# A change to a kernel

A Trainium2 kernel in Tile. Each change is traced through the code before it is run; then its result is given, and at the end why.

## The inputs

From the reference program:

~~~python
D_MODEL = 1024
BATCH = 1
SEQ = 512
DEPTH = 1
GRID_W = 64
CTX_LEN = 256
CHUNK = 128
RET_HEADS = 4
RET_DK = 128
RET_DV = 128
ML_HEADS = 4
ML_DH = 128
RET_W = RET_HEADS * RET_DK
RET_VW = RET_HEADS * RET_DV
ML_W = ML_HEADS * ML_DH
N_ML_GATES = 4 * ML_HEADS
FFN_HIDDEN = -((-8 * D_MODEL) // (3 * 256)) * 256
ROPE_BASE = 10000.0
EPS = 1e-6
IN_WIDTHS = (RET_W, RET_W, RET_VW, RET_VW, ML_W, ML_W, ML_W, ML_W, N_ML_GATES, D_MODEL, D_MODEL)
IN_COLS = sum(IN_WIDTHS)
DEPTH_2 = 4
N_MIXERS = 3
N_A = (DEPTH_2 + 2) // 3
N_B = (DEPTH_2 + 1) // 3
N_C = DEPTH_2 // 3
NORM_EPS = 1e-6
Q_BLOCK = 128
NEG_INF = -1e30
MOD_GAIN = 0.5
A_HEADS = 8
A_Q_RANK = 512
A_KV_RANK = 256
A_NOPE = 128
A_ROPE = 64
A_VDIM = 128
A_WIDTH = A_HEADS * A_VDIM
A_IN = A_Q_RANK + A_KV_RANK + A_ROPE + A_WIDTH
B_HEADS = 16
B_KV_HEADS = 4
B_GROUP = B_HEADS // B_KV_HEADS
B_HDIM = 64
B_WINDOW = 128
B_BLOCK = 128
B_WIDTH = B_HEADS * B_HDIM
B_KVW = B_KV_HEADS * B_HDIM
C_WIDTH = D_MODEL
def setup_inputs(seed=0):
    out = dict(first_inputs(seed))
    for name, value in second_inputs(seed + 1).items():
        if name != "x":
            out[name + "_2"] = value
    return out
def setup_inputs(seed=0):
    import zlib
    import numpy as np
    out = dict(_drawn_inputs(seed))
    spreads = {}
    factors = {'norm1_gain': 5.105,
     'norm2_gain': 8.0,
     'g_pre_2': 7.23,
     'g_post_2': 8.0,
     'a_g_q_2': 8.0,
     'a_g_kv_2': 8.0,
     'b_sink_2': 8.0,
     'c_conv_b_2': 5.258,
     'c_f_freq_2': 8.0}
    for name, (base, spread) in spreads.items():
        noise = np.random.default_rng([zlib.crc32(name.encode()), seed]).standard_normal(out[name].shape)
        drawn = base * np.exp(spread * noise) if base else spread * noise
        out[name] = __import__('jax').numpy.asarray(drawn.astype(out[name].dtype))
    for name, factor in factors.items():
        out[name] = (out[name] * factor).astype(out[name].dtype)
    return out
~~~

## The kernel

This version passes the check below. Parts that the changes do not touch are left out, as marked.

~~~python
import math
from contextlib import ExitStack
from itertools import islice
import numpy as np
import concourse.bass as bass
import concourse.tile as tile
from concourse import mybir
F32 = mybir.dt.float32
F32R = mybir.dt.float32r
AF = mybir.ActivationFunctionType
ALU = mybir.AluOpType
AX = mybir.AxisListType
PSUM = bass.MemoryType.PSUM
DRAM = bass.MemoryType.DRAM
D = 1024
N = 512
NC = 256
KT = D // 128
FFN = 2816
# ... lines 20 to 39 left out
    cols = (t % 64).astype(np.float32)
    out = []
    for width, dup in ((128, 1), (64, 2)):
# ... lines 43 to 51 left out
def host_constants():
    p = np.arange(128)[:, None]
    ident = np.eye(128, dtype=np.float32)
    rc, rs, ac, as_ = _rope_tables()
# ... lines 56 to 64 left out
    first = {"rc": rc, "rs": rs, "tpos": np.ascontiguousarray(tpos), "dist": dist}
    second = {"ac": ac, "as": as_}
    return {"parts": parts, "first": first, "second": second}
def conv_constants():
# ... lines 69 to 102 left out
    lo, hi = math.log(1e-2) / 1.5, math.log(1e-2) / 0.3
# ... lines 104 to 106 left out
def pack(parts):
    off, cols, o = {}, [], 0
# ... lines 109 to 117 left out
def mix(*items):
    live = [[g, n, 0] for g, n in items if g is not None]
    while live:
        x = min(live, key=lambda x: x[2] / x[1])
        try:
            next(x[0])
        except StopIteration:
            live.remove(x)
            continue
        x[2] += 1
        yield
def weave(*items):
    for _ in mix(*items):
        pass
def chain(*gens):
    for g in gens:
        yield from g
LATE = "g_pre_2"
class HL:
    def __init__(self, hi, lo):
        self.hi, self.lo = hi, lo
    def __getitem__(self, key):
# ... lines 140 to 148 stand in the diff
        self.late.append(sq)
# ... lines 150 to 174 stand in the diff
    def __init__(self, tc, I, coff, dbg=None):
        self.tc, self.nc, self.I, self.coff = tc, tc.nc, I, coff
        self.dbg = dbg or {}
        self.st = ExitStack()
    def pool(self, name, bufs=1, space=None, st=None):
        kw = {"space": space} if space is not None else {}
        return (st or self.st).enter_context(self.tc.tile_pool(name=name, bufs=bufs, **kw))
    def dump(self, name, ap):
        if name in self.dbg:
            for k, t in enumerate(ap):
                self.nc.sync.dma_start(self.dbg[name][:, k, :], t)
    def setup(self):
        nc, I = self.nc, self.I
# ... lines 188 to 194 left out
        self.bp = self.pool("big", BIG)
        self.sp = self.pool("small", 4)
# ... lines 197 to 199 left out
        self.xd = self.dp.tile([KT, 128, N], F32, name="xd")
        self.cd = self.dp.tile([KT, 128, NC], F32, name="cd")
        self.gd = [self.dp.tile([KT, 128, n], F32, name="gd" + str(n)) for n in (N, NC)]
        self.od = [self.dp.tile([KT, 128, n], F32, name="od" + str(n)) for n in (N, NC)]
# ... lines 204 to 209 left out
        self.ident = self.c["ident"]
        self.ones1 = self.cp.tile([128, 1], F32, name="ones1")
# ... lines 212 to 214 left out
        self.eps = self.cp.tile([128, 1], F32, name="eps")
# ... lines 216 to 262 left out
    def col(self, name, r0, n=1):
        o = self.po[name] + r0
        return self.pc[:, o:o + n]
    def mm(self):
        return self.pp.tile([128, 512], F32, tag="mm", name="mm")
    def mm2(self):
        return self.p2.tile([128, 1024], F32, tag="mm2", name="mm2")
    def t(self, n=512, dt=F32):
# ... lines 271 to 283 stand in the diff
        if n == 512:
            return [self.b() for _ in range(kt)]
        out = []
        for k in range(0, kt, 2):
            p = self.b()
            out += [p[:, 0:256], p[:, 256:512]]
        return out[:kt]
    def split(self, dst, src):
        self.nc.scalar.copy(dst.hi, src)
        self.nc.vector.tensor_tensor(dst.lo, src, dst.hi.bitcast(F32), ALU.subtract)
    def wload(self, W, r0, kt, c0, n):
        raw = self.wr.tile([128, 1024], F32, tag="raw", name="raw")[:, :kt * n].rearrange("p (k c) -> p k c", k=kt)
        self.nc.sync.dma_start(raw, W[r0:r0 + 128 * kt, c0:c0 + n].rearrange("(k p) c -> p k c", p=128))
        return raw
    def wslot(self, kt, n):
        h, l = (self.wh.tile([128, 1024], F32R, tag=x, name=x)[:, :kt * n].rearrange("p (k c) -> p k c", k=kt)
                for x in ("whi", "wlo"))
        return HL(h, l)
    def wm(self, W, r0, kt, c0, n=128):
# ... lines 303 to 314 stand in the diff
        nc = self.nc
        n = len(pairs)
        for i, (l, r) in enumerate(pairs):
            nc.tensor.matmul(ps, l.hi, r.hi, start=start and i == 0, stop=False)
            nc.tensor.matmul(ps, l.hi, r.lo, start=False, stop=False)
            nc.tensor.matmul(ps, l.lo, r.hi, start=False, stop=stop and i == n - 1)
    def proj(self, w, act, n, c0=0, m=128):
        ps = self.mm()[:m, :n]
        self.mac(ps, [(x[:, c0:c0 + m], a) for x, a in zip(w, act)])
# ... lines 324 to 329 stand in the diff
        tm = []
        for j in range(nt):
            a, b = self.b(), self.b()
            for h, t in enumerate((a, b)):
                nc.sync.dma_start(t, src[128 * j:128 * j + 128, 512 * h:512 * h + 512])
            tm.append((a, b))
        yield
        for k in range(KT):
            ps = self.mm()
            for j in range(nt):
                nc.tensor.transpose(ps[:, 128 * j:128 * j + 128], tm[j][k // 4][:, 128 * (k % 4):128 * (k % 4) + 128], self.ident)
            (nc.scalar.copy if k % 2 else nc.vector.tensor_copy)(dst[k], ps[:, :n])
            yield
    def mod(self, W, w0, cond, bias, dst_x, dst_c):
        nc = self.nc
        acc = self.ap.tile([128, 256], F32, tag="acc", name="acc")
        for k2 in range(0, KT, 2):
            ps = self.mm()[:, :256]
            for k in (k2, k2 + 1):
                raw = self.wload(W, 128 * k, 1, w0, 1024)
# ... lines 350 to 366 left out
    def mod_stream(self):
# ... lines 368 to 374 left out
        for l in range(4):
            v = [self.c2.tile([128, 2, 8], F32, name=f"mod{l}{i}") for i in range(5)]
            self.mo[l] = (v[3], v[0], v[4])
            for i in range(3):
# ... lines 379 to 381 left out
                for j in range(2 if both else 1):
                    if i == 1:
                        nc.vector.scalar_tensor_tensor(v[3][:, j, :], v[1][:, j, :], 1.0, self.col("g_pre_2", 8 * l, 8), ALU.add, ALU.mult)
                    if i == 2:
                        nc.vector.tensor_tensor(v[4][:, j, :], v[2][:, j, :], self.col("g_post_2", 8 * l, 8), ALU.mult)
                self.have.add(6 + 3 * l + i)
                yield
    def mods(self, n):
        return islice(self.stream, n), n
    def need(self, i):
# ... lines 392 to 398 stand in the diff
    def rstd1(self, x):
        r = Rms(self, N, DH, 1, None)
        r.add(x)
        return r
    def apply(self, x, bc, n, G, S, dst, kt):
        nc = self.nc
        for k in range(kt):
            t = self.t(n)
            nc.vector.scalar_tensor_tensor(t, x[k], G[:, k:k + 1], bc, ALU.mult, ALU.mult)
            d = dst[k]
            if S is None:
                self.split(d, t)
            else:
                nc.scalar.activation(d.hi, t, AF.Identity, bias=S[:, k:k + 1])
                nc.vector.scalar_tensor_tensor(d.lo, t, S[:, k:k + 1], d.hi.bitcast(F32), ALU.add, ALU.subtract)
            yield
    def norm_apply(self, *a):
        for _ in self.apply(*a):
            pass
    def hl(self, pool, shape, tag):
        return HL(pool.tile(shape, F32R, tag=tag + "h", name=tag + "h"), pool.tile(shape, F32R, tag=tag + "l", name=tag + "l"))
# ... lines 420 to 423 left out
        nc.scalar.activation(a, a, AF.Exp, scale=-1.0)
# ... lines 425 to 434 left out
    def first_block(self):
        nc, I = self.nc, self.I
        st = ExitStack()
        c1 = mp = self.pool("c1", 1, st=st)
        C, X = self.actf(KT, NC), self.actf(KT, N)
        first = self.rows(False, nc.sync)
# ... lines 441 to 447 left out
        late = self.rows(True, nc.gpsimd)
# ... lines 449 to 455 left out
        def spill():
# ... lines 457 to 460 left out
        mv = self.mv
# ... lines 462 to 481 left out
        W = I["w_in"][0]
# ... lines 483 to 583 left out
            nc.vector.scalar_tensor_tensor(sw, sw, scale, cf["rs"], ALU.mult, ALU.mult)
# ... lines 585 to 660 left out
                    nc.vector.tensor_tensor(sw, sw, cf["rs"], ALU.mult)
# ... lines 662 to 687 left out
        def ret_chain(pair):
            o = out[pair, False]
            for u in range(2):
# ... lines 691 to 708 left out
                S = yield from scores(o.K[u], o.q[u])
# ... lines 710 to 737 left out
        def ml_chain(pair):
            o = out[pair, True]
            for u in range(2):
                h = 2 * pair + u
                S = yield from scores(o.K[u], o.q[u])
                zs = []
                for d in range(2):
# ... lines 745 to 763 left out
                    for n, i in enumerate(range(4) if d == 0 else range(3, -1, -1)):
                        bias = cw[:, 2 + i, r:r + 1]
                        dd = self.t()
                        sl = slice(128 * i, 128 * i + 128)
                        nc.scalar.activation(dd[:, sl], dg[:, sl], AF.Exp, bias=bias)
                        w = slice(128 * i, N) if d == 0 else slice(0, 128 * i + 128)
                        rest = slice(128 * i + 128, N) if d == 0 else slice(0, 128 * i)
# ... lines 771 to 773 left out
                        P = HL(self.t(dt=F32R), self.t(dt=F32R))[:, w]
# ... lines 775 to 812 left out
        merged = self.acts(KT, N)
        def merge():
            for k in range(KT):
                if k >= nbg:
                    yield from bgate(k)
                a, b = sg.pop((k, 4112)), sg.pop((k, 5136))
                for t, nm, y in ((a, "w_ret_up", yret), (b, "w_ml_up", yml)):
                    nc.vector.tensor_tensor(t, self.proj(self.wm(I[nm][0], 0, 4, 128 * k), y, N), t, ALU.mult)
                    yield
                nc.vector.tensor_tensor(a, a, b, ALU.add)
                self.split(merged[k], a)
        weave((merge(), 22), self.mods(4))
# ... lines 825 to 869 stand in the diff
        nc.gpsimd.dma_start(self.sink, I["b_sink_2"].rearrange("a h -> (a h)").partition_broadcast(128))
        self.swm = self.c2.tile([128, 384], F32R, name="swm")
        zz = self.t(384)
        nc.vector.memset(zz, 0.0)
# ... lines 874 to 880 stand in the diff
        self.cs = {}
# ... lines 882 to 964 stand in the diff
            self.nc.scalar.copy(sw[a:a + 32, :], ps[a + 32:a + 64, :])
            self.nc.scalar.copy(sw[a + 32:a + 64, :], ps[a:a + 32, :])
# ... lines 967 to 982 left out
        ps = self.mm()
# ... lines 984 to 986 left out
    def softmax(self, S, P, rd, scale, sink=None):
# ... lines 988 to 994 left out
        nc.scalar.activation(P, S, AF.Exp, bias=s[:, 1:2], scale=scale, accum_out=s[:, 2:3])
# ... lines 996 to 999 left out
    def transposed(self, blocks):
        ps = self.mm()
        for i, b in enumerate(blocks):
            self.nc.tensor.transpose(ps[:, 128 * i:128 * i + 128], b, self.ident)
        n = 128 * len(blocks)
        d = HL(self.t(n, F32R), self.t(n, F32R))
        self.split(d, ps[:, :n])
# ... lines 1007 to 1020 stand in the diff
            if len(late) > lag:
                second()
                yield
        while late:
            second()
            yield
    def mla(self, j, ctx_out, bg):
        nc, I = self.nc, self.I
        W, Wq, Wkv = I["a_w_in_2"][j], I["a_w_q_2"][j], I["a_w_kv_2"][j]
        scale = 192 ** -0.5
        ns = (N, NC)
        kv32 = [self.actf(2, N), self.actf(2, NC)]
        q32 = [None, None]
        qn = [None, None]
        kvn = [self.acts(2, N), self.acts(2, NC)]
# ... lines 1036 to 1048 stand in the diff
                    nc.scalar.copy(q32[i][c], ps)
                    rq[i].add(q32[i][c])
                    if c == 3:
                        qn[i] = self.acts(4, n)
                        self.norm_apply(q32[i], rq[i].rstd(), n, self.col("a_g_q_2", 4 * j, 4), None, qn[i], 4)
                elif c < 6:
                    nc.scalar.copy(kv32[i][c - 4], ps)
                    rkv[i].add(kv32[i][c - 4])
                    if c == 5:
                        self.norm_apply(kv32[i], rkv[i].rstd(), n, self.col("a_g_kv_2", 2 * j, 2), None, kvn[i], 2)
                elif c == 6:
                    self.split(kr[i], self.rope64(ps) if i == 0 else ps)
                else:
                    t = self.t(n)
                    nc.scalar.activation(t, ps, AF.Silu)
# ... lines 1064 to 1072 stand in the diff
                return [t[:, k, :] for k in range(KT)]
            return f
        order = [4, 5, 6] + list(range(7, 15)) + [0, 1, 2, 3]
        weave((self.stream_tiles([(load(c), use(c, 0), use(c, 1) if ctx_out or c in (4, 5, 6) else None) for c in order], WB - 2), 30), bg)
        H = {}
        def prep(hp):
            vp = self.wslot(2, 256)
            for u in range(2):
                raw = self.wload(Wkv, 0, 2, 512 * hp + 256 * u, 256)
# ... lines 1082 to 1091 left out
            V = []
            for i, t0 in ((1, 0), (0, 0), (0, 2)):
                ps = self.mm()
                for u in range(2):
                    self.proj_t(kvn[i], 128 * (t0 + u), vp, ps[:, 256 * u:256 * u + 256])
                d = self.bhl()
                self.split(d, ps)
                V += [d[:, 0:256], d[:, 256:512]]
                yield
# ... lines 1101 to 1109 stand in the diff
                t = self.wslot(4, 128)
                self.split(rp[:, :, 64 * u:64 * u + 64], raw[:, :, 128:192])
                self.split(t, raw[:, :, 0:128])
                o = H[2 * hp + u]
                o.update(q=[], qs=[x[u] if x else None for x in qs])
                for i, n in ((0, N), (1, NC))[:2 if ctx_out else 1]:
                    q = self.bhl(n)
# ... lines 1117 to 1119 left out
            rp = [rp[:, k, :] for k in range(4)]
# ... lines 1121 to 1124 left out
        def stageA(h, i):
            o = H[h]
            n = (N, NC)[i]
            o["P", i], o["rd", i] = [], self.sp.tile([128, 4], F32, tag="rd", name="rd")
            for qt in range(n // 128):
                sl = slice(128 * qt, 128 * qt + 128)
# ... lines 1131 to 1135 left out
                    nc.tensor.matmul(dst, o["qs"][i][:, sl], kr[x].hi, start=False, stop=False)
                    nc.tensor.matmul(dst, o["qs"][i][:, sl], kr[x].lo, start=False, stop=True)
                tot = 768 if i == 0 else 256
                P = self.P(tot)
# ... lines 1140 to 1162 left out
        for h in range(8):
            two = ctx_out
# ... lines 1165 to 1171 left out
    def swa(self, bg):
        nc, I = self.nc, self.I
        W = I["b_w_in_2"][0]
        scale = 64 ** -0.5
        ns = (N, NC)
# ... lines 1177 to 1179 left out
        V, ks, gq, gs = [], {}, {}, {}
        def vproj():
            wv = self.wv(W, 1280)
            for i, t0 in ((0, 0), (0, 2), (1, 0)):
                ps = self.mm()
                for u in range(2):
                    self.proj_t(self.h[i], 128 * (t0 + u), wv, ps[:, 256 * u:256 * u + 256])
                d = self.bhl()
                self.split(d, ps)
# ... lines 1189 to 1197 stand in the diff
                    r = self.t(n)
                    nc.scalar.copy(r, ps)
                for v in range(2):
                    a, b = slice(64 * v, 64 * v + 64), slice(64 - 64 * v, 128 - 64 * v)
                    hi, lo = ks[i, g + v] = self.bhl(n).both()
                    nc.scalar.copy(hi[a, :], r[a, :])
                    nc.vector.tensor_tensor(lo[a, :], r[a, :], hi[a, :].bitcast(F32), ALU.subtract)
                    nc.scalar.copy(hi[b, :], hi[a, :].bitcast(F32))
# ... lines 1206 to 1233 stand in the diff
                                          for u in range(2)], 0)
        U = {}
        def stageA(g, i, qt):
            sl = slice(128 * qt, 128 * qt + 128)
# ... lines 1238 to 1241 left out
            for v in range(4):
# ... lines 1243 to 1252 left out
                P = self.P(nb + 256)
# ... lines 1254 to 1258 left out
        def stageB(g, i, qt):
            Ps, rd, blocks, sl = U.pop((g, i, qt))
# ... lines 1261 to 1292 left out
    def filter_setup(self):
        nc, I = self.nc, self.I
# ... lines 1295 to 1323 left out
        for z, n in zip(zs, (N, NC)):
            ps = self.mm()
            nc.tensor.matmul(ps[0:64, :n], w1, z, start=True, stop=True)
            h = sine(ps[0:64, :n], n, sm[:, 3:4])
            yield
# ... lines 1329 to 1335 stand in the diff
            yield
    def filters(self):
        ahead = None
        for x in ((0, 0), (0, 1), (1, 0), (1, 1), None):
            head = self.filter_head(*x) if x else None
# ... lines 1341 to 1343 left out
            ahead = x and (*x, *head)
    def filter_head(self, cg, o):
        nc, I = self.nc, self.I
# ... lines 1347 to 1349 left out
        nc.sync.dma_start(wb, W3[:, 2048 + 1024 * o + 512 * cg:2048 + 1024 * o + 512 * cg + 512])
        dl = self.b()
# ... lines 1352 to 1358 stand in the diff
            nc.vector.tensor_tensor(l[0:64, :], t, w[0:64, :].bitcast(F32), ALU.subtract)
            nc.scalar.copy(w[64:128, :], w[0:64, :].bitcast(F32))
            ws.append((w, l[0:64, :]))
        return dl, ws
    def filter_unit(self, cg, o, dl, ws):
        nc, I = self.nc, self.I
        for i, nt in ((0, 2), (1, 1)):
# ... lines 1366 to 1410 left out
    def hyena(self, bg):
        nc, I = self.nc, self.I
        W = I["c_w_in_2"][0]
        ns = (N, NC)
        F, G = [], []
        def tables():
# ... lines 1417 to 1421 left out
            for lst, nm in ((F, "k_dftc"), (G, "k_idftc")):
                a = self.b()
                nc.sync.dma_start(a, I[nm])
                lst.append(a)
        def table(lst, i, s, kt, m, w):
            if i == 0:
                return lst[s][:, 256 * kt + m:256 * kt + m + w]
            return lst[4][:, 128 * s + m:128 * s + m + w]
# ... lines 1430 to 1439 stand in the diff
                    nc.scalar.activation(t, ps, AF.Silu)
                    g = U[c, i, 2][u]
                    nc.vector.tensor_tensor(g, g, t, ALU.mult)
                    return
                d = U[c, i, q][u]
                nc.scalar.activation(d, ps, AF.Identity, scale=self.col("c_conv_w_2", 24 + r), bias=self.col("c_conv_b_2", r))
                nc.vector.scalar_tensor_tensor(d[:, 1:n], ps[:, 0:n - 1], self.col("c_conv_w_2", r), d[:, 1:n], ALU.mult, ALU.add)
# ... lines 1447 to 1453 stand in the diff
            half, nt = n // 2, n // 256
            z = U.pop((c, i, 0))
            for o in range(2):
                gx = U.pop((c, i, 1 + o))
# ... lines 1458 to 1476 left out
                for jt in range(nt):
                    kk = self.wr.tile([128, 1024], F32, tag="raw", name="raw")
                    nc.sync.dma_start(kk, self.ks[i][o, jt, c])
                    ps2 = self.mm2()
                    for par in range(2):
# ... lines 1482 to 1487 left out
                        m1, m2, y = self.t(), self.t(), self.P(512)
# ... lines 1489 to 1497 left out
                for u in range(2):
# ... lines 1499 to 1511 left out
                    if o:
                        nc.sync.dma_start(self.od[i][2 * c + u], gx[u])
                    yield
                z = gx
        weave((dense(0, WB - 2), 16))
        tables()
# ... lines 1518 to 1538 stand in the diff
            elif l == 1:
# ... lines 1540 to 1564 stand in the diff
    from concourse.bass_utils import run_bass_kernel_spmd
    nc = bacc.Bacc("TRN2", target_bir_lowering=False, num_devices=1)
    arrays = {n: np.ascontiguousarray(v) for n, v in inputs.items()}
    coff = {}
    for n, p in host_constants().items():
# ... lines 1570 to 1573 left out
    I = {n[3:-5]: nc.dram_tensor(n, v.shape, mybir.dt.from_np(v.dtype), kind="ExternalInput").ap() for n, v in arrays.items()}
# ... lines 1575 to 1579 left out
~~~

## The check

Each version is built for the chip and then run in the instruction-level simulator with its race detector on. The run must end, and the outputs must be finite and agree with the reference within bounds. A version can fail by a data race, a semaphore race, a deadlock, NaN or inf, wrong values, a read of memory that it has not written, or a refusal by the build. The simulator fills memory that was never written with NaN and refuses most reads of bytes that still belong to an earlier tile. Tile gives a tile its slot at its first write; tiles of one tag take their slots in the order in which the code first writes them, while other ready work may be reordered; a deadlock over slots is found when the kernel is built.

## Change 1, to the kernel above

~~~diff
--- before.py
+++ after.py
@@ -140,9 +140,16 @@
         return HL(self.hi[key], self.lo[key])
     def both(self):
         return self.hi, self.lo
+class Bank:
+    def __init__(self, ps):
+        self.ps, self.o = ps, 0
+    def take(self, n):
+        self.o += n
+        return self.ps[:, self.o - n:self.o]
 class Rms:
-    def __init__(self, k, n, width, count, ps):
-        self.k, self.n, self.width, self.count, self.ps, self.i, self.late = k, n, width, count, ps, 0, []
+    def __init__(self, k, n, width, count, bank):
+        self.k, self.n, self.width, self.count, self.i, self.late = k, n, width, count, 0, []
+        self.cols = bank and bank.take(count * n // 128)
     def add(self, x):
         sq = self.k.t(self.n)
         self.k.nc.scalar.activation(sq, x, AF.Square)
@@ -150,25 +157,22 @@
         while len(self.late) > RL:
             self.sum(self.late.pop(0))
     def sum(self, sq):
-        nc, n = self.k.nc, self.n
+        for j in range(self.n // 128):
+            c = self.count * j + self.i
+            self.k.nc.tensor.matmul(self.cols[:, c:c + 1], sq[:, 128 * j:128 * j + 128], self.k.ones1, start=True, stop=True)
         self.i += 1
-        for j in range(n // 128):
-            def add(start=False):
-                return nc.tensor.matmul(self.ps[:, j:j + 1], sq[:, 128 * j:128 * j + 128], self.k.ones1, start=start,
-                                        stop=self.i == self.count and j == n // 128 - 1)
-            if self.i == 1 and j == 0:
-                self.first = add(True)
-            else:
-                with self.k.tc.issue_after(self.first.ins):
-                    add()
     def rstd(self):
         nc, nt = self.k.nc, self.n // 128
-        if self.ps is None:
-            self.ps = self.k.mm()
+        if self.cols is None:
+            self.cols = Bank(self.k.mm()).take(self.count * nt)
         while self.late:
             self.sum(self.late.pop(0))
-        s = self.k.sp.tile([128, 8], F32, tag="rs", name="rs")
-        nc.scalar.activation(s[:, :nt], self.ps[:, :nt], AF.Sqrt, bias=self.k.eps, scale=1.0 / self.width)
+        s = self.k.sp.tile([128, 12], F32, tag="rs", name="rs")
+        v = self.cols
+        if self.count > 1:
+            v = s[:, 8:8 + nt]
+            nc.vector.tensor_reduce(v, self.cols.rearrange("p (j i) -> p j i", i=self.count), AX.X, ALU.add)
+        nc.scalar.activation(s[:, :nt], v, AF.Sqrt, bias=self.k.eps, scale=1.0 / self.width)
         nc.vector.reciprocal(s[:, 4:4 + nt], s[:, :nt])
         return self.k.over_columns([s[:, 4 + j:5 + j] for j in range(nt)], 128)
 class Kern:
@@ -271,13 +275,13 @@
         return self.tp.tile([128, 512], dt, tag="t", name="t")[:, :n]
     def P(self, n=512, dt=F32):
         return self.Pp.tile([128, 768], dt, tag="P", name="P")[:, :n]
-    def b(self, dt=F32):
-        return self.bp.tile([128, 512], dt, tag="b", name="b")
+    def b(self, n=512, dt=F32):
+        return self.bp.tile([128, 512], dt, tag="b", name="b")[:, :n]
     def bhl(self, n=512):
         if n <= 256:
-            t = self.b(F32R)
+            t = self.b(dt=F32R)
             return HL(t[:, 0:n], t[:, 256:256 + n])
-        return HL(self.b(F32R)[:, :n], self.b(F32R)[:, :n])
+        return HL(self.b(dt=F32R)[:, :n], self.b(dt=F32R)[:, :n])
     def acts(self, kt, n):
         return [self.bhl(n) for _ in range(kt)]
     def actf(self, kt, n):
@@ -303,12 +307,19 @@
         t = self.wslot(kt, n)
         self.split(t, self.wload(W, r0, kt, c0, n))
         return [t[:, k, :] for k in range(kt)]
-    def wheld(self, W, c0, slot):
-        hi, lo = ([slot(dt=F32R)[:, 0:512].rearrange("p (k c) -> p k c", k=4) for _ in range(2)] for _ in range(2))
-        raw = self.wload(W, 0, KT, c0, 128)
-        for i in range(2):
-            self.split(HL(hi[i], lo[i]), raw[:, 4 * i:4 * i + 4, :])
-        return [HL(hi[k // 4][:, k % 4, :], lo[k // 4][:, k % 4, :]) for k in range(KT)]
+    def wheld(self, W, c0, slot, r0=0, kt=KT):
+        if slot is None:
+            return self.wm(W, r0, kt, c0)
+        per = 6 if kt == 6 and slot == self.P else 4
+        raw = self.wload(W, r0, kt, c0, 128)
+        out = []
+        for k in range(0, kt, per):
+            n = min(per, kt - k)
+            hi, lo = (slot(128 * n, F32R) for _ in range(2))
+            t = HL(hi.rearrange("p (k c) -> p k c", k=n), lo.rearrange("p (k c) -> p k c", k=n))
+            self.split(t, raw[:, k:k + n, :])
+            out += [t[:, x, :] for x in range(n)]
+        return out
     def wv(self, W, c0):
         return self.wm(W, 0, 4, c0, 256) + self.wm(W, 512, 4, c0, 256)
     def mac(self, ps, pairs, start=True, stop=True):
@@ -324,6 +335,22 @@
         return ps
     def proj_t(self, act, t0, w, ps):
         self.mac(ps, [(a[:, t0:t0 + 128], x) for x, a in zip(w, act)])
+    def lead(self, loads, h, late, first=None):
+        b2 = self.mm2()
+        banks = [b2[:, 0:512], b2[:, 512:1024], self.mm()]
+        ws = [f(x) for f, x in zip(loads, (self.P, self.P, None))]
+        def early():
+            if first:
+                yield from first(ws)
+            for w, ps in zip(ws, banks):
+                self.mac(ps[:, 0:256], [(x, a[:, 0:256]) for x, a in zip(w, h)])
+                yield
+        yield from mix((late, 16), (early(), 6))
+        for k in range(KT):
+            for w, ps in zip(ws, banks):
+                self.mac(ps[:, 256:512], [(w[k], h[k][:, 256:512])], k == 0, k == KT - 1)
+            yield
+        return banks
     def load_T(self, src, n, dst):
         nc = self.nc
         nt = n // 128
@@ -392,7 +419,7 @@
         while i not in self.have:
             next(self.stream)
     def rstd(self, xs, n, width):
-        r = Rms(self, n, width, len(xs), self.mm())
+        r = Rms(self, n, width, len(xs), Bank(self.mm()))
         for x in xs:
             r.add(x)
         return r.rstd()
@@ -825,45 +852,84 @@
         X = self.actf(KT, N)
         for k in range(KT):
             nc.sync.dma_start(X[k], self.xd[k])
-        def wout():
-            for k in range(KT):
-                ps = self.proj(self.wm(I["w_out"][0], 0, KT, 128 * k), merged, N)
-                nc.vector.scalar_tensor_tensor(X[k], ps, mv[2][:, 0, k:k + 1], X[k], ALU.mult, ALU.add)
-                rs.add(X[k])
-                yield
-        rs = Rms(self, N, D, KT, self.mm2())
-        weave((wout(), 8), self.mods(2))
-        self.dump("xmix", X)
+        halves = [slice(0, 256), slice(256, 512)]
+        def passes(W, r0, kt, act, gate, slots, rs):
+            ws = [None] * KT
+            for g, sl in enumerate(halves):
+                for k in range(KT) if g == 0 else (5, 6, 7, 3, 4, 0, 1, 2):
+                    if g == 0:
+                        ws[k] = self.wheld(W, 128 * k, slots[k], r0, kt)
+                    ps = self.proj(ws[k], [a[:, sl] for a in act], 256)
+                    nc.vector.scalar_tensor_tensor(X[k][:, sl], ps, gate[:, 0, k:k + 1], X[k][:, sl], ALU.mult, ALU.add)
+                    rs[g].add(X[k][:, sl])
+                    yield
+        def norm2(g):
+            sl = halves[g]
+            yield from self.apply([x[:, sl] for x in X], rs[g].rstd(), 256, G2, mv[3][:, 0, :], [x[:, sl] for x in h2], KT)
+        def sums(width):
+            b2 = self.mm2()
+            return [Rms(self, 256, width, KT, Bank(b2[:, 512 * g:512 * g + 512])) for g in range(2)]
+        self.need(4)
         G2 = c1.tile([128, 8], F32, name="G2")
         nc.vector.scalar_tensor_tensor(G2, mv[4][:, 0, :], 1.0, self.col("norm2_gain", 0, 8), ALU.add, ALU.mult)
         h2 = self.acts(KT, N)
-        weave((self.apply(X, rs.rstd(), N, G2, mv[3][:, 0, :], h2, KT), 8))
+        rs = sums(D)
+        b, P = self.b, self.P
+        out = passes(I["w_out"][0], 0, KT, merged, mv[2], [b, b, b, P, P, None, None, None], rs)
+        weave((islice(out, KT), KT), self.mods(2))
+        weave((out, KT), (norm2(0), KT))
         Wi, Wo = I["w_ffn_in"][0], I["w_ffn_out"][0]
+        def weights(j, s):
+            return lambda slot=None: self.wheld(Wi, FFN * s + 128 * j, slot)
+        early = {}
+        def head():
+            todo = [(0, 0), (0, 1), (1, 0)]
+            banks = yield from self.lead([weights(*x) for x in todo], h2, norm2(1))
+            early.update(zip(todo, banks))
+        weave((head(), 1))
+        def hidden(j0, nj):
+            hid = self.acts(nj, N)
+            for j in range(j0, j0 + nj):
+                gs = self.t()
+                ps = [early.pop((j, x)) if (j, x) in early else self.proj(weights(j, x)(), h2, N) for x in range(2)]
+                nc.scalar.activation(gs, ps[0], AF.Silu)
+                nc.vector.tensor_tensor(gs, ps[1], gs, ALU.mult)
+                self.split(hid[j - j0], gs)
+                yield
+            return hid
         def ffn():
-            for g, (j0, nj) in enumerate(((0, 8), (8, 8), (16, 6))):
-                hid = self.acts(nj, N)
-                for j in range(j0, j0 + nj):
-                    gs = self.t()
-                    nc.scalar.activation(gs, self.proj(self.wm(Wi, 0, KT, 128 * j), h2, N), AF.Silu)
-                    nc.vector.tensor_tensor(gs, self.proj(self.wm(Wi, 0, KT, FFN + 128 * j), h2, N), gs, ALU.mult)
-                    self.split(hid[j - j0], gs)
+            for j0 in (0, 8):
+                hid = yield from hidden(j0, 8)
+                for k in range(KT):
+                    ps = self.proj(self.wm(Wo, 128 * j0, 8, 128 * k), hid, N)
+                    nc.vector.scalar_tensor_tensor(X[k], ps, mv[5][:, 0, k:k + 1], X[k], ALU.mult, ALU.add)
                     yield
-                for k in range(KT):
-                    ps = self.proj(self.wm(Wo, 128 * j0, nj, 128 * k), hid, N)
-                    nc.vector.scalar_tensor_tensor(X[k], ps, mv[5][:, 0, k:k + 1], X[k], ALU.mult, ALU.add)
-                    if g == 2:
-                        rs.add(X[k])
-                    yield
-        rs = Rms(self, N, D, KT, self.mm2())
-        weave((ffn(), 46), self.mods(14))
-        bc = rs.rstd()
-        rs = Rms(self, N, D, KT, self.mm2())
-        for k in range(KT):
-            nc.vector.scalar_tensor_tensor(X[k], X[k], self.col("final_gain", k), bc, ALU.mult, ALU.mult)
-            rs.add(X[k])
-        self.dump("x1", X)
+        weave((ffn(), 32), self.mods(14))
+        self.need(7)
+        last = hidden(16, 6)
+        hid = []
+        def collect():
+            hid.extend((yield from last))
+        weave((collect(), 6), (self.context(), 17))
+        rs = sums(D)
+        r2 = sums(D)
+        self.h[0] = self.acts(KT, N)
+        m = self.mo[0]
+        def norm3(g):
+            sl = halves[g]
+            x = [t[:, sl] for t in X]
+            bc = rs[g].rstd()
+            for k in range(KT):
+                nc.vector.scalar_tensor_tensor(x[k], x[k], self.col("final_gain", k), bc, ALU.mult, ALU.mult)
+                r2[g].add(x[k])
+                nc.sync.dma_start(self.xd[k][:, sl], x[k])
+                yield
+            yield from self.apply(x, r2[g].rstd(), 256, m[0][:, 0, :], m[1][:, 0, :], [t[:, sl] for t in self.h[0]], KT)
+        out = passes(Wo, 2048, 6, hid, mv[5], [b, P, P, P, P, None, None, None], rs)
+        weave((islice(out, KT), KT))
+        weave((out, KT), (norm3(0), 16))
         st.close()
-        return X, rs
+        self.pending = norm3(1)
     def second_setup(self):
         nc, I = self.nc, self.I
         self.sink = self.c2.tile([128, 16], F32, name="sink")
@@ -874,7 +940,7 @@
         nc.vector.tensor_copy(zz[:, 0:128], self.c["mcaus"])
         nc.vector.tensor_copy(zz[:, 256:384], self.c["mrev"])
         nc.vector.tensor_copy(self.swm, zz)
-        self.mo, self.have = {}, set()
+        self.mo, self.have, self.h = {}, set(), {}
         self.mv = [self.c2.tile([128, 2, 8], F32, name=f"mv{i}") for i in range(6)]
         self.stream = self.mod_stream()
     def axial(self):
@@ -882,83 +948,86 @@
         for k, (o, n) in self.coff["second"].items():
             self.cs[k] = self.b()
             self.nc.sync.dma_start(self.cs[k], self.I["k_second"][:, o:o + n])
-    def pre(self, m, X, rs, j, n, spill, out):
-        h = out[j] = self.acts(KT, n)
-        g = self.apply(X, rs.rstd(), n, m[0][:, j, :], m[1][:, j, :], h, KT)
-        for k in range(KT):
-            if spill is not None:
-                self.nc.sync.dma_start(spill[k], X[k])
-            next(g)
-            yield
-    def post(self, m, y, rs, X, rs2, j, n):
-        nc = self.nc
-        bc = rs.rstd()
-        for k in range(KT):
-            t = self.t(n)
-            nc.vector.scalar_tensor_tensor(t, y[k], m[2][:, j, k:k + 1], bc, ALU.mult, ALU.mult)
-            nc.vector.tensor_tensor(X[k], X[k], t, ALU.add)
-            if rs2 is not None:
-                rs2.add(X[k])
-            yield
-    def lagged(self, nk, two, lag):
-        out = [(0, k) for k in range(nk)]
-        if two:
-            for k in range(nk):
-                out.insert(min(2 * k + lag, len(out)), (1, k))
-        return out
-    def layer_end(self, l, W, two):
+    def layer_end(self, l, W):
         nc = self.nc
         m = self.mo[l]
-        ns = (N, NC)[:1 + two]
-        acts, ys, X, rs = [], [], [], []
-        rp = self.mm2()
-        for i, n in enumerate(ns):
-            a = self.acts(KT, n)
+        groups = ([(1, 0)] if l < 3 else []) + [(0, 0), (0, 256)]
+        b2 = self.mm2()
+        banks = [Bank(b2[:, 512 * z:512 * z + 512]) for z in range(2)]
+        h = {0: self.acts(KT, N), 1: self.acts(KT, NC)} if l < 3 else None
+        slots = [self.b] * 3 + [self.P] * 2 + [None] * 3
+        ws = {}
+        class Group:
+            pass
+        def product(z):
+            o = Group()
+            i, t0 = groups[z]
+            acts = []
+            for k in range(0, KT, 2):
+                t = self.t()
+                nc.sync.dma_start(t.rearrange("p (k c) -> p k c", k=2), self.od[i][k:k + 2, :, t0:t0 + 256].rearrange("k p c -> p k c"))
+                a = self.bhl()
+                self.split(a, t)
+                acts += [a[:, 0:256], a[:, 256:512]]
+            o.y = [self.b() for _ in range(KT // 2)]
+            o.rs = Rms(self, 256, D, KT, banks[z % 2])
+            for k in (5, 6, 7, 3, 4, 0, 1, 2) if z == len(groups) - 1 else range(KT):
+                if z == 0:
+                    ws[k] = self.wheld(W, 128 * k, slots[k])
+                ps = self.proj(ws[k], acts, 256)
+                y = o.y[k // 2][:, 256 * (k % 2):256 * (k % 2) + 256]
+                nc.vector.tensor_copy(y, ps)
+                o.rs.add(y)
+                yield
+            live[z] = o
+        def rest(z):
+            o = live.pop(z)
+            i, t0 = groups[z]
+            dram = (self.xd, self.cd)[i]
+            def load(k):
+                t = self.t()
+                nc.sync.dma_start(t.rearrange("p (k c) -> p k c", k=2), dram[k:k + 2, :, t0:t0 + 256].rearrange("k p c -> p k c"))
+                return t
+            ahead = [load(0), load(2)]
+            bc = o.rs.rstd()
+            if l < 3:
+                r2 = Rms(self, 256, D, KT, banks[z % 2])
             for k in range(KT):
-                t = self.t(n)
-                nc.sync.dma_start(t, self.od[i][k])
-                self.split(a[k], t)
-            acts.append(a)
-            ys.append(self.actf(KT, n))
-            rs.append(Rms(self, n, D, KT, rp[:, 512 * i:512 * i + 512]))
-        order = self.lagged(KT, two, KT - 1)
-        ws = {}
-        def product(part):
-            for i, k in part:
-                if i == 0:
-                    slot = self.P if 3 <= k < 5 else self.b if 5 <= k < 7 else None
-                    ws[k] = self.wheld(W, 128 * k, slot) if two and slot else self.wm(W, 0, KT, 128 * k)
-                ps = self.proj(ws.pop(k) if i == len(ns) - 1 else ws[k], acts[i], ns[i])
-                nc.vector.tensor_copy(ys[i][k], ps)
-                rs[i].add(ys[i][k])
-                yield
-        def residual(i, n):
-            x = self.actf(KT, n)
-            for k in range(KT):
-                nc.sync.dma_start(x[k], (self.xd, self.cd)[i][k])
-            X.append(x)
-        cut = order.index((0, KT - 1)) + 1
-        weave((product(order[:cut]), cut))
-        for i, n in enumerate(ns):
-            residual(i, n)
-        if l == 3:
-            weave((self.post(m, ys[0], rs[0], X[0], None, 0, N), 8))
-            return X
-        self.need(6 + 3 * l + 5)
-        rp2 = self.mm2()
-        r2 = [Rms(self, n, D, KT, rp2[:, 512 * i:512 * i + 512]) for i, n in enumerate(ns)]
-        h = self.h = {}
-        m2 = self.mo[l + 1]
-        def rest(i, n):
-            yield from self.post(m, ys[i], rs[i], X[i], r2[i], i, n)
-            spill = (self.xd, self.cd if l < 2 else None)[i]
-            yield from self.pre(m2, X[i], r2[i], i, n, spill, h)
-        weave((rest(0, N), 16), (product(order[cut:]), len(order) - cut))
-        self.pending = rest(1, NC)
-        return X
-    def flush(self, n=None):
-        for _ in islice(self.pending, n):
-            pass
+                y = o.y[k // 2]
+                if k % 2 == 0:
+                    x = ahead.pop(0)
+                    if k + 4 < KT:
+                        ahead.append(load(k + 4))
+                s = slice(256 * (k % 2), 256 * (k % 2) + 256)
+                nc.vector.scalar_tensor_tensor(y[:, s], y[:, s], m[2][:, i, k:k + 1], bc, ALU.mult, ALU.mult)
+                nc.vector.tensor_tensor(y[:, s], y[:, s], x[:, s], ALU.add)
+                if l < 3:
+                    r2.add(y[:, s])
+                    if k % 2 and (i == 0 or l < 2):
+                        nc.sync.dma_start(dram[k - 1:k + 1, :, t0:t0 + 256].rearrange("k p c -> p k c"), y.rearrange("p (k c) -> p k c", k=2))
+                elif k % 4 == 3:
+                    self.store(o.y[k // 2 - 1:k // 2 + 1], t0, 128 * (k - 3))
+                yield
+            if l < 3:
+                m2 = self.mo[l + 1]
+                y = [t[:, s] for t in o.y for s in (slice(0, 256), slice(256, 512))]
+                yield from self.apply(y, r2.rstd(), 256, m2[0][:, i, :], m2[1][:, i, :], [t[:, t0:t0 + 256] for t in h[i]], KT)
+        live = {}
+        if l < 3:
+            self.need(6 + 3 * l + 5)
+        for z in range(len(groups)):
+            weave((product(z), KT), (rest(z - 1), 16) if z else (None, 1))
+        self.pending = rest(len(groups) - 1)
+        self.h = h
+    def store(self, ys, t0, c0):
+        nc = self.nc
+        for j in range(2):
+            ps, o = self.mm(), self.b()
+            for k in range(4):
+                a = 256 * (k % 2) + 128 * j
+                nc.tensor.transpose(ps[:, 128 * k:128 * k + 128], ys[k // 2][:, a:a + 128], self.ident)
+            (nc.scalar.copy if j else nc.vector.tensor_copy)(o, ps)
+            nc.sync.dma_start(self.out[t0 + 128 * j:t0 + 128 * j + 128, c0:c0 + 512], o)
     def swap32(self, ps, n):
         sw = self.t(n)
         for a in (0, 64):
@@ -1007,14 +1076,24 @@
         return d
     def stream_tiles(self, items, lag):
         late = []
+        if self.pending:
+            lead, items = items[:3], items[3:]
+            def context(ws):
+                for (_, _, f), w in zip(lead, ws):
+                    if f:
+                        f(self.proj(w, self.h[1], NC))
+                        yield
+            norm, self.pending = self.pending, None
+            banks = yield from self.lead([x[0] for x in lead], self.h[0], norm, context)
+            for (_, f, _), ps in zip(lead, banks):
+                f(ps)
+                yield
         def second():
-            self.flush()
             w, f = late.pop(0)
-            f(w)
+            f(self.proj(w, self.h[1], NC))
         for load, fx, fc in items:
             w = load()
-            fx(w)
-            self.flush(6)
+            fx(self.proj(w, self.h[0], N))
             yield
             if fc is not None:
                 late.append((w, fc))
@@ -1036,13 +1115,13 @@
         kr = [self.bhl(), self.bhl(NC)]
         self.axial()
         gd = self.gd
-        r1, r2 = self.mm2(), self.mm2()
-        rkv = [Rms(self, n, 256, 2, r1[:, 512 * i:512 * i + 512]) for i, n in enumerate(ns)]
-        rq = [Rms(self, n, 512, 4, r2[:, 512 * i:512 * i + 512]) for i, n in enumerate(ns)]
+        b2 = self.mm2()
+        banks = [Bank(b2[:, 512 * i:512 * i + 512]) for i in range(2)]
+        rkv = [Rms(self, n, 256, 2, banks[i]) for i, n in enumerate(ns)]
+        rq = [Rms(self, n, 512, 4, banks[i]) for i, n in enumerate(ns)]
         def use(c, i):
             n = ns[i]
-            def f(w):
-                ps = self.proj(w, self.h[i], n)
+            def f(ps):
                 if c < 4:
                     if c == 0:
                         q32[i] = self.actf(4, n)
@@ -1064,9 +1143,9 @@
                     nc.sync.dma_start(gd[i][c - 7], t)
             return f
         def load(c):
-            def f():
+            def f(slot=None):
                 if c != 6:
-                    return self.wm(W, 0, KT, 128 * c if c < 6 else 832 + 128 * (c - 7))
+                    return self.wheld(W, 128 * c if c < 6 else 832 + 128 * (c - 7), slot)
                 t, raw = self.wslot(KT, 128), self.wload(W, 0, KT, 768, 64)
                 self.split(t[:, :, 0:64], raw)
                 self.split(t[:, :, 64:128], raw)
@@ -1101,9 +1180,9 @@
             for u in range(2):
                 H[2 * hp + u]["V"] = [v[:, 128 * u:128 * u + 128] for v in V]
             rp = self.wslot(4, 128)
-            qs = [[self.b(F32R), self.b(F32R)], None]
+            qs = [[self.b(dt=F32R), self.b(dt=F32R)], None]
             if ctx_out:
-                t = self.b(F32R)
+                t = self.b(dt=F32R)
                 qs[1] = [t[:, 0:256], t[:, 256:512]]
             for u in range(2):
                 raw = self.wload(Wq, 0, 4, 384 * hp + 192 * u, 192)
@@ -1189,9 +1268,8 @@
                 V.extend([d[:, 0:256], d[:, 256:512]])
                 yield
         def keys(g, i):
-            def f(w):
+            def f(ps):
                 n = ns[i]
-                ps = self.proj(w, self.h[i], n)
                 if i == 0:
                     r = self.rope64(ps)
                 else:
@@ -1206,28 +1284,27 @@
                     nc.scalar.copy(lo[b, :], lo[a, :].bitcast(F32))
             return f
         def queries(g, u, i):
-            def f(w):
+            def f(ps):
                 if u == 0:
                     if i == 0:
-                        gq[g, i] = [self.b(F32R) for _ in range(4)]
+                        gq[g, i] = [self.b(dt=F32R) for _ in range(4)]
                     else:
-                        q = [self.b(F32R) for _ in range(2)]
+                        q = [self.b(dt=F32R) for _ in range(2)]
                         gq[g, i] = [q[0][:, 0:256], q[0][:, 256:512], q[1][:, 0:256], q[1][:, 256:512]]
-                ps = self.proj(w, self.h[i], ns[i])
                 self.stacks(self.rope64(ps) if i == 0 else ps, ns[i], *gq[g, i][2 * u:2 * u + 2])
             return f
         def gating(g, u, i):
-            def f(w):
+            def f(ps):
                 if u == 0:
                     gs[g, i] = self.actf(2, ns[i])
-                nc.scalar.activation(gs[g, i][u], self.proj(w, self.h[i], ns[i]), AF.Silu)
+                nc.scalar.activation(gs[g, i][u], ps, AF.Silu)
             return f
         def dense(g, lag=0):
             items = []
             if g % 2 == 0:
-                items.append((lambda: self.wm(W, 0, KT, 1024 + 64 * g), keys(g, 0), keys(g, 1)))
+                items.append((lambda slot=None: self.wheld(W, 1024 + 64 * g, slot), keys(g, 0), keys(g, 1)))
             for u in range(2):
-                items.append((lambda u=u: self.wm(W, 0, KT, 256 * g + 128 * u), queries(g, u, 0), queries(g, u, 1)))
+                items.append((lambda slot=None, u=u: self.wheld(W, 256 * g + 128 * u, slot), queries(g, u, 0), queries(g, u, 1)))
             yield from self.stream_tiles(items, lag)
         def gate(g):
             yield from self.stream_tiles([(lambda u=u: self.wm(W, 0, KT, 1536 + 256 * g + 128 * u), gating(g, u, 0), gating(g, u, 1))
@@ -1329,7 +1406,7 @@
             ps = self.mm()
             nc.tensor.matmul(ps[0:64, :n], w2, h, start=True, stop=True)
             h = sine(ps[0:64, :n], n, sm[:, 4:5])
-            f = self.b(F32R)[:, :n]
+            f = self.b(dt=F32R)[:, :n]
             nc.scalar.copy(f[0:64, :], h)
             nc.vector.tensor_tensor(f[64:128, :], h, f[0:64, :].bitcast(F32), ALU.subtract)
             self.fh.append(f)
@@ -1352,7 +1429,7 @@
         nc.sync.dma_start(dl, I["k_fdelta"][cg])
         ws = []
         for op in (ALU.add, ALU.subtract):
-            w, l = self.b(F32R), self.b(F32R)
+            w, l = self.b(dt=F32R), self.b(dt=F32R)
             t = self.t()[0:64, :]
             nc.vector.tensor_tensor(t, wf, wb, op)
             nc.scalar.copy(w[0:64, :], t)
@@ -1430,10 +1507,9 @@
         U = {}
         def use(c, q, u, i):
             n = ns[i]
-            def f(w):
+            def f(ps):
                 if u == 0 and q < 3:
                     U[c, i, q] = self.actf(2, n)
-                ps = self.proj(w, self.h[i], n)
                 r = 8 * q + 2 * c + u
                 if q == 3:
                     t = self.t(n)
@@ -1447,7 +1523,7 @@
                 nc.vector.scalar_tensor_tensor(d[:, 0:n - 1], ps[:, 1:n], self.col("c_conv_w_2", 48 + r), d[:, 0:n - 1], ALU.mult, ALU.add)
             return f
         def dense(c, lag=0):
-            yield from self.stream_tiles([(lambda q=q, u=u: self.wm(W, 0, KT, 1024 * q + 256 * c + 128 * u), use(c, q, u, 0), use(c, q, u, 1))
+            yield from self.stream_tiles([(lambda slot=None, q=q, u=u: self.wheld(W, 1024 * q + 256 * c + 128 * u, slot), use(c, q, u, 0), use(c, q, u, 1))
                                           for q in range(4) for u in range(2)], lag)
         def conv(i, c):
             n = ns[i]
@@ -1518,21 +1594,19 @@
         for c in range(4):
             cv = mix((conv(0, c), 16), (conv(1, c), 12))
             weave((cv, 28), (dense(c + 1), 16) if c < 3 else bg)
-    def second_block(self, X, rs):
+    def context(self):
         I = self.I
         C = self.actf(KT, NC)
-        self.h = {}
-        def ctx():
-            yield from self.load_T(I["ctx_2"][0], NC, C)
-            r = Rms(self, NC, D, KT, self.mm())
-            for x in C:
-                r.add(x)
-            yield from self.pre(self.mo[0], C, r, 1, NC, self.cd, self.h)
-            C.clear()
-        self.need(7)
-        weave((self.pre(self.mo[0], X, rs, 0, N, self.xd, self.h), 8))
-        X.clear()
-        self.pending = ctx()
+        h = self.h[1] = self.acts(KT, NC)
+        g = self.load_T(I["ctx_2"][0], NC, C)
+        yield from g
+        for k in range(KT):
+            self.nc.sync.dma_start(self.cd[k], C[k])
+        m = self.mo[0]
+        yield from self.apply(C, self.rstd(C, NC, D), NC, m[0][:, 1, :], m[1][:, 1, :], h, KT)
+    def second_block(self, out):
+        I = self.I
+        self.out = out
         for l, W in enumerate((I["a_w_out_2"][0], I["b_w_out_2"][0], I["c_w_out_2"][0], I["a_w_out_2"][1])):
             if l % 3 == 0:
                 self.mla(l // 3, l < 3, self.mods(12))
@@ -1540,25 +1614,13 @@
                 self.swa(self.mods(8))
             else:
                 self.hyena(self.mods(8))
-            self.h = {}
-            X = self.layer_end(l, W, l < 3)
-        return X[0]
-    def store_T(self, X, out):
-        nc = self.nc
-        for j in range(4):
-            for b in range(2):
-                o = self.b()
-                ps = self.mm()
-                for i in range(4):
-                    nc.tensor.transpose(ps[:, 128 * i:128 * i + 128], X[4 * b + i][:, 128 * j:128 * j + 128], self.ident)
-                (nc.scalar.copy if b else nc.vector.tensor_copy)(o, ps)
-                nc.sync.dma_start(out[128 * j:128 * j + 128, 512 * b:512 * b + 512], o)
+            self.layer_end(l, W)
+        weave((self.pending, 8))
 def body(tc, I, coff, out):
     k = Kern(tc, I, coff)
     k.setup()
-    X, rs = k.first_block()
-    X = k.second_block(X, rs)
-    k.store_T(X, out)
+    k.first_block()
+    k.second_block(out)
     k.st.close()
 def kernel(**inputs):
     import concourse.bacc as bacc
~~~

### Trace

1. Hunks in order.
- `Bank.take` and `Rms` give each sum of squares its own PSUM column; `rs` grows to 12 columns.
- `b(n, dt)` returns a slice, and callers use `dt=F32R`.
- `wheld` takes `slot, r0, kt`.
- `lead` is new: one `mm2`, one `mm`, and weights in 8 `P` tiles plus one `wslot`.
- `first_block` gains `passes`, `norm2`, `sums`, `hidden`, `norm3` and `context()`; the pending generator is `norm3(1)`.
- `self.h` is initialised in `second_setup`.
- `layer_end` becomes 256-column groups, and `store` replaces `store_T`.
- `stream_tiles`, `mla`, `swa` and `hyena` now pass `ps` into each use function.

2. Do the new `Rms` columns spoil one another? `sum` writes `c = self.count * j + self.i` with `start=True, stop=True`. For count 8 and n 256, the columns are i=0: 0, 8; i=3: 3, 11; i=7: 7, 15. The read is `"p (j i) -> p j i", i=self.count`, which matches. The Trainium skill's PSUM page says that a starting matmul clears bits over the bank, not data. No column is accumulated into twice, so the clears harm nothing. Removing `issue_after` takes away an order that only accumulation needed.

3. Two `Rms` objects share a bank in `mla`: for `i`=0, 8 + 16 = 24 columns; for `i`=1, 4 + 8 = 12. In `layer_end`, bank 0 takes rs and r2 of groups 0 and 2, 64 columns in all. All fit in 512, and `take` makes them disjoint. No other kind of matmul goes to those banks.

4. Operands of the reduction: VectorE reads one PSUM input and writes fp32 SBUF at `s[:, 8:8 + nt]`, with nt at most 4, so it ends at 12. With count 1 and bank None, `take(nt)` gives exactly nt columns and the square root reads them directly. This is legal and in bounds.

5. `wheld` shapes: kt 8 gives chunks 4 and 4, each hi and lo 512 wide, so 4 tiles. With kt 6 and `P`, one chunk of 6, 768 wide, fits the P tile and takes 2 tiles. With kt 6 and `b`, chunks of 4 and 2. `raw` is 6*128=768, and the Wo rows 2048 to 2816 end exactly at FFN. P totals: 2*4=8 (`passes` w_out), 4*2=8 (Wo), 2*4=8 (`lead`), 2*4=8 (`layer_end`). The old `layer_end` held k 3 and 4 in P, 8 as well.

6. Can held weights starve the `whi` slots? Three are None (5, 6, 7), and the second pass uses them first. The old order held 0, 1, 2 beside 7, so at least four slots sufficed there. This closes.

7. `b` tiles. w_out second pass: merged 16, X 8, h2 16, weights 12, total 52. Hidden tail with context: h2 16, hid 12, X 8, C 4, load_T 4, h[1] 8, total 52. `layer_end` last product: h 24, weights 12, acts 8, y 4+4, total 52. `BIG` is not printed, so it is likely, not shown, that these working sets fit.

8. `lead` accumulation. `early` closes columns 0:256 of each bank. Then for k=0, 4, 7 the second loop issues `start` at k=0 and `stop` at k=7 on 256:512. The three open groups are in three banks, so a start clears no live group. Columns 0:256 keep their data.

9. Does `lead` read halves not yet written? In the first block, `weave((out, KT), (norm2(0), KT))` exhausts `norm2(0)` before `head`, and `mix((late, 16), (early(), 6))` exhausts `norm2(1)` before the loop on 256:512. For layers, group (0, 0) finishes in the weave at z=2; h[1] finished at z=1. In the first block `context` filled h[1]. All readers follow writers.

10. `mm2` slots in the first `mla` are tight if only two exist: rs and r2 tiles are live, then mla's `b2`, then lead's. Trip by trip: late step 1 reads rs[1]; early steps 1 to 3 are context, where c=5 writes mla's `b2`. The fourth early step is taken only when L/16 > 3/6, so L is at least 9. `norm3`'s ninth step evaluates `r2[g].rstd()`. Thus r2's last read is issued before lead's first write, and two slots suffice. For layers, `rest` has its `r2.rstd()` at the same ninth step and only one older tile.

11. The third bank is `mm()`, first written at early step 6, after that rstd. The bank count is not printed, so it is likely, not shown, that there are enough.

12. Generators: `islice(out, KT)` takes eight trips and leaves `out` at g=1. `norm2(0)` then calls `rs[0].rstd()`, whose eight adds are done. Second-pass order 5,6,7,3,4,0,1,2 covers all k. `early` in `hidden` supplies (0,0), (0,1), (1,0); (1,1) is projected. Rebinding `out` follows the retention chains.

13. Modulation readiness: `need(4)` precedes G2, and `need(7)` precedes `m[0]`, which is made at i==1, number 7. For l=0, `need(11)` covers the next layer; l=2 needs 17, which covers the last gain at l=3.

14. After `st.close()`, `norm3(1)` touches X, `self.h`, `self.mo`, `final_gain`, rs, r2 and `self.xd`. The X and h tiles are from `bp`, and mo from `c2`; G2 in `c1` is not read. This is safe.

15. Residual DRAM: `rest` loads pairs k, k+1 two ahead and stores only the pair just finished, k-1 and k, so a load never meets an overwritten pair. Context is saved for l<2 and read last at l=2. `norm3` saves both column halves, the second inside `lead`, before layer 0's end.

16. Could `swa`'s `vproj` read h[0][256:512] before `lead` fills it? Its call is left out. The old version read h[1] in it while the context was still pending until `stream_tiles` flushed, so running ahead of `dense` would already have failed. `hyena` runs `dense(0, WB - 2)` alone first. `mla` projects from kvn only afterwards.

17. `store`: k=3 passes y[0:2] to columns 0:512, k=7 passes y[2:4] to 512:1024; block offset `256 * (k % 2) + 128 * j` picks tokens t0+128j. Both groups cover 512 rows.

18. Weighing: no step leads to a failure. The riskiest new access is lead's read of freshly normalised h[256:512], closed by `yield from mix(...)` before the loop. Next is `mm2` turnover, closed by the ninth-step count. Unprinted pool sizes and the `swa` call leave some doubt. The forecast is a pass.

Verdict before the run: it passes the check (chance of passing: 74 in 100).

### Result

The version passed the check.

## Why change 1 passed

A near version read memory that it had not written, or went out of bounds:

~~~text
RuntimeError: Attempt to read data for sbuf tensor b_9252 (id: 1524) accessed memory that's potentially conflicting with
  - b_8800 (line 279, 
~~~

From that version to this one:

~~~diff
--- before.py
+++ after.py
@@ -336,18 +336,20 @@
     def proj_t(self, act, t0, w, ps):
         self.mac(ps, [(a[:, t0:t0 + 128], x) for x, a in zip(w, act)])
-    def lead(self, loads, h, first=None):
+    def lead(self, loads, h, late, first=None):
         b2 = self.mm2()
         banks = [b2[:, 0:512], b2[:, 512:1024], self.mm()]
         ws = [f(x) for f, x in zip(loads, (self.P, self.P, None))]
-        if first:
-            yield from first(ws)
-        for w, ps in zip(ws, banks):
-            self.mac(ps[:, 0:256], [(x, a[:, 0:256]) for x, a in zip(w, h)])
-            yield
+        def early():
+            if first:
+                yield from first(ws)
+            for w, ps in zip(ws, banks):
+                self.mac(ps[:, 0:256], [(x, a[:, 0:256]) for x, a in zip(w, h)])
+                yield
+        yield from mix((late, 16), (early(), 6))
         for k in range(KT):
             for w, ps in zip(ws, banks):
                 self.mac(ps[:, 256:512], [(w[k], h[k][:, 256:512])], k == 0, k == KT - 1)
             yield
-        return ws, banks
+        return banks
     def load_T(self, src, n, dst):
         nc = self.nc
@@ -883,7 +885,7 @@
         def head():
             todo = [(0, 0), (0, 1), (1, 0)]
-            ws, banks = yield from self.lead([weights(*x) for x in todo], h2)
+            banks = yield from self.lead([weights(*x) for x in todo], h2, norm2(1))
             early.update(zip(todo, banks))
-        weave((norm2(1), 8), (head(), 11))
+        weave((head(), 1))
         def hidden(j0, nj):
             hid = self.acts(nj, N)
@@ -1082,10 +1084,6 @@
                         f(self.proj(w, self.h[1], NC))
                         yield
-            g = self.lead([x[0] for x in lead], self.h[0], context)
-            banks = []
-            def run():
-                banks.extend((yield from g)[1])
-            yield from mix((self.pending, 16), (run(), 14))
-            self.pending = None
+            norm, self.pending = self.pending, None
+            banks = yield from self.lead([x[0] for x in lead], self.h[0], norm, context)
             for (_, f, _), ps in zip(lead, banks):
                 f(ps)
~~~

The change could most easily have broken in `lead`, whose last loop reads `h[k][:, 256:512]` while the pending generator fills those columns. `yield from mix((late, 16), (early(), 6))` returns only when both generators are exhausted, so all writes are traced before the first `self.mac(ps[:, 256:512], ...)`.

The near version ran the whole of `lead` inside `mix((self.pending, 16), (run(), 14))`. The pending generator writes half k of `h` at its step 9+k. `run` takes three context steps and three early ones, and reads k at step 7+k. Before k=0 is read, `run` stands at 6/14 (0.429), so pending has made only 7 steps (7/16 = 0.438) and needs 9. Before k=7, 13/14 is below 15/16, so pending has 15 steps and needs 16.

The `h` tile already held its slot through columns 0:256, so columns 256:512 still carried an earlier `b` tile's bytes. That fits the message, where `b_9252` conflicts with `b_8800`. That `b_9252` is an `h[0]` tile is likely, not named.

The deciding rule is the message's, and the check's: a tile's bytes must be written before they are read. Tile orders a read only after writes already traced.

On a chip. No chip run of this version is shown, and a pass in the simulator leaves that open.

The trace in hindsight. The forecast was right. Step 9 decided it: the mix exhausts `late` before the loop over columns 256:512, which is exactly what the near version lacked. Step 10's count recomputes: the fourth early step needs late past 8/16, because the tie goes to the first item, so late has made 9 steps. The totals of 52 `b` tiles and the 24, 12 and 64 bank columns recount. One inference in step 6 is false: `lagged(KT, two, KT - 1)` puts (1, 0) before (0, 7), so the old order had used weight 0 before it loaded weight 7. It held only 1 and 2 beside 7, which shows that three `whi` slots sufficed, not four. Three held weights still fit in three slots, so the conclusion of step 6 stands. 

Steps 6, 7, 10 and 11 rest on pool sizes that are not printed, and step 16 on the left-out `swa` call, argued by guess from the older version. Part of step 13 rests on left-out lines of the modulation stream. The pass settles these doubts.

To carry over. Where interleaved Python generators fill and read the same tile, compute the step at which each part is written and read under the mix ratio. Prefer finishing the writer before tracing the reader, since the scheduler orders only against writes already traced.
